# A change to a kernel

A Trainium2 kernel in Tile for eight cores. Each change is traced through the code before it is run; then its result is given, and at the end why.

## The inputs

From the reference program:

~~~python
D_MODEL = 1024
BATCH = 1
SEQ = 2048
DEPTH = 2
N_MIXERS = 2
N_A = (DEPTH + 1) // 2
N_B = DEPTH // 2
WIDTH = 3 * D_MODEL // 2
LRU_HEADS = 12
LRU_BLOCK = WIDTH // LRU_HEADS
CONV_A = 4
CONV_B = 3
LRU_C = 8.0
NORM_EPS = 1e-6
kernel_name = "hybrid_rglru_shortconv_trunk"
_drawn_inputs = setup_float32
def setup_float32(seed: int = 0) -> dict:
    key = jax.random.key(0)
    ks = jax.random.split(key, 16)
    f32 = jnp.float32
    x = jax.random.normal(ks[0], (BATCH, SEQ, D_MODEL), f32)
    norm_g = 1.0 + 0.02 * jax.random.normal(ks[1], (DEPTH, D_MODEL), f32)
    a_w_in = jax.random.normal(ks[2], (N_A, D_MODEL, 2 * WIDTH), f32) * D_MODEL ** -0.5
    a_conv_w = jax.random.normal(ks[3], (N_A, CONV_A, WIDTH), f32) * CONV_A ** -0.5
    a_conv_b = 0.02 * jax.random.normal(ks[4], (N_A, WIDTH), f32)
    a_gate_w = jax.random.normal(ks[5], (N_A, LRU_HEADS, LRU_BLOCK, 2 * LRU_BLOCK), f32) * LRU_BLOCK ** -0.5
    a_gate_b = 0.02 * jax.random.normal(ks[6], (N_A, LRU_HEADS, 2 * LRU_BLOCK), f32)
    a0 = jax.random.uniform(ks[7], (N_A, WIDTH), f32, minval=0.9, maxval=0.999)
    a_lambda = jnp.log(a0) - jnp.log1p(-a0)
    a_w_out = jax.random.normal(ks[8], (N_A, WIDTH, D_MODEL), f32) * WIDTH ** -0.5
    b_w_in = jax.random.normal(ks[9], (N_B, D_MODEL, 4 * WIDTH), f32) * D_MODEL ** -0.5
    b_conv_w = jax.random.normal(ks[10], (N_B, CONV_B, WIDTH), f32) * CONV_B ** -0.5
    b_w_out = jax.random.normal(ks[11], (N_B, WIDTH, D_MODEL), f32) * WIDTH ** -0.5
    final_g = 1.0 + 0.02 * jax.random.normal(ks[12], (D_MODEL,), f32)
    return {"x": x, "norm_g": norm_g, "a_w_in": a_w_in, "a_conv_w": a_conv_w,
            "a_conv_b": a_conv_b, "a_gate_w": a_gate_w, "a_gate_b": a_gate_b,
            "a_lambda": a_lambda, "a_w_out": a_w_out, "b_w_in": b_w_in,
            "b_conv_w": b_conv_w, "b_w_out": b_w_out, "final_g": final_g}
def setup_float32(seed=0):
    import zlib
    import numpy as np
    out = dict(_drawn_inputs(seed))
    spreads = {}
    factors = {'a_gate_b': 8.0, 'final_g': 2.887}
    for name, (base, spread) in spreads.items():
        noise = np.random.default_rng([zlib.crc32(name.encode()), seed]).standard_normal(out[name].shape)
        drawn = base * np.exp(spread * noise) if base else spread * noise
        out[name] = __import__('jax').numpy.asarray(drawn.astype(out[name].dtype))
    for name, factor in factors.items():
        out[name] = (out[name] * factor).astype(out[name].dtype)
    return out
def setup_inputs():
    return {k: jnp.asarray(v).astype(jnp.bfloat16) for k, v in setup_float32(0).items()}
~~~

## The kernel

This version passes the check below. Lines that stand in the diff are not repeated here, as marked.

~~~python
import concourse.bass as bass
import concourse.tile as tile
from concourse import mybir
from concourse.libnrt import (
    PhysicalAddress,
    get_dma_mask_from_physical,
    logical_to_physical_core_id,
)
F32 = mybir.dt.float32
BF = mybir.dt.bfloat16
ALU = mybir.AluOpType
AF = mybir.ActivationFunctionType
ENG = mybir.EngineType
GROUPS = [list(range(8))]
D = 1024
W = 1536
KD = 8
H = 12
P = 128
EPS = 1e-6
NP = 3
def input_shard_spec():
    return {}
def kernel(tc, ins, outs):
    nc = tc.nc
    V, S, G, T, SP = nc.vector, nc.scalar, nc.gpsimd, nc.tensor, nc.sync
    pid = nc.partition_id()
    x = ins["x"][0]
    w_in_a = ins["a_w_in"][0].rearrange("(k p) c -> p k c", p=P)
    w_out_a = ins["a_w_out"][0].rearrange("(k p) c -> p k c", p=P)
    w_in_b = ins["b_w_in"][0].rearrange("(k p) c -> p k c", p=P)
    w_out_b = ins["b_w_out"][0].rearrange("(k p) c -> p k c", p=P)
# ... lines 33 to 39 stand in the diff
        tc.manual_schedule(engines={ENG.PE, ENG.Activation, ENG.SP, ENG.DVE}),
    ):
        def bank(dtype=F32):
            return pp.tile([P, 512 if dtype == F32 else 1024], dtype, name="ps", tag="ps")
        ident = cp.tile([P, P], BF, name="ident")
        G.memset(ident[:], 0.0)
        G.affine_select(
            out=ident[:], in_=ident[:], compare_op=ALU.not_equal, fill=1.0, base=0,
            pattern=[[-1, P]], channel_multiplier=1,
        )
        nhalf = cp.tile([P, 1], F32, name="nhalf")
        V.memset(nhalf[:], -0.5)
# ... lines 52 to 82 stand in the diff
            if t0 is None:
                V.tensor_scalar(ms[:n], ss1, 1.0 / D, EPS, ALU.mult, ALU.add)
            else:
# ... lines 86 to 163 stand in the diff
            c0 = (h % 3) * P
            for k in range(KD):
# ... lines 166 to 179 stand in the diff
            for t in range(2):
# ... lines 181 to 196 stand in the diff
        af = [ap.tile([P, 6, 2], F32, name=f"af{g}") for g in range(2)]
        def emit_aend(g):
            h0, n = 6 * g, 6
            lg = tp.tile([P, 6, 2], F32, name="lg", tag="lg")
            V.scalar_tensor_tensor(
                lg[:], rsum[:, h0 : h0 + n, :], 128.0, spm4[:, h0 : h0 + n].unsqueeze(2).broadcast_to([P, n, 2]), ALU.add, ALU.mult
            )
            S.activation(csend[g][:, 0], lg[:], AF.Exp)
# ... lines 205 to 221 stand in the diff
                inc = cc.remote_dma_broadcast_einops(
                    crecv[g][:], csend[g][:].rearrange("p a h s -> p (a h s)"), remote_sem=rs, repeat="R p f -> S p R f"
                )
                cc.wait_inc(rs, inc, acquire=[crecv[g][:]])
        seq = [ap.tile([P, 2, 6, 17], F32, name=f"seq{g}") for g in range(2)]
        pre = [ap.tile([P, 6, 17], F32, name=f"pre{g}") for g in range(2)]
        for g in range(2):
            V.memset(seq[g][:], 0.0)
        def carry(g):
            h0, n = 6 * g, 6
            rv = crecv[g][:].rearrange("p r (a h s) -> p a h s r", a=2, h=n)
            for q in range(2):
                V.tensor_copy(seq[g][:, q, :, 1:17].rearrange("p h (s r) -> p h s r", s=2), rv[:, q])
            V.tensor_tensor_scan(
                pre[g][:].rearrange("p h c -> p (h c)"), seq[g][:, 0].rearrange("p h c -> p (h c)"),
                seq[g][:, 1].rearrange("p h c -> p (h c)"), 0.0, ALU.mult, ALU.add,
            )
            hin = tp.tile([P, n, 2], F32, name="hin", tag="hin")
            for s in range(2):
# ... lines 241 to 252 stand in the diff
            if 0 <= i - 1 < H:
# ... lines 254 to 270 stand in the diff
            for t in range(2):
                h = 2 * j + t
                for k in range(KD):
                    T.matmul(
                        ps[:, t * 256 : (t + 1) * 256], w_g[h // 3][:, k, (h % 3) * P : (h % 3 + 1) * P],
# ... lines 276 to 299 stand in the diff
            T.matmul(
                ps[:], y, wt[h // 3][:, h % 3, nn * 512 : (nn + 1) * 512],
                start=h == 0, stop=h == H - 1,
            )
        for h in range(6):
            for s in range(2):
                for nn in range(2):
                    mm_out(pso[s][nn], ya[:, h, s * P : (s + 1) * P], w_oa, h, nn)
        for s in range(2):
# ... lines 309 to 336 stand in the diff
        yb = [ap.tile([P, H, P], BF, name=f"yb{s}", tag=f"t{4+s}") for s in range(2)]
        V.memset(vrecv[0][:, 0, :], 0.0)
        def proj(ps, off, which, c, s):
# ... lines 340 to 346 stand in the diff
            for t in range(2):
# ... lines 348 to 355 stand in the diff
            )
        def halo(s):
            G.tensor_copy(vsend[s][:], vt[s][:, :, 128:130])
            with tc.collective(replica_groups=GROUPS, shared_outs=[vrecv[s][:, 1:9, :]], sems=1) as cc:
                (rs,) = cc.sems
                inc = cc.remote_dma_broadcast_einops(
                    vrecv[s][:, 1:9, :], vsend[s][:].rearrange("p h c -> p (h c)"), remote_sem=rs, repeat="R p f -> S p R f"
                )
                cc.wait_inc(rs, inc, acquire=[vrecv[s][:, 1:9, :]])
        def halo_in(s):
            if s == 1:
                V.tensor_copy(vrecv[1][:, 0, :], vrecv[0][:, 8, :])
            V.tensor_copy(
                vt[s][:, :, 0:2],
# ... lines 370 to 376 stand in the diff
        def bgg(s, j):
            ps = bank()
            for t in range(2):
# ... lines 380 to 386 stand in the diff
                yb[s][:, 2 * j : 2 * j + 2, :], sg[:].rearrange("p (t c) -> p t c", t=2),
# ... lines 388 to 426 stand in the diff
            cgxv(0, j)
            if j == 0:
                norm_b1(1)
        halo(0)
        norm_b2(1)
        for j in range(6):
            cgxv(1, j)
            if j == 0:
                halo_in(0)
            for c in range(max(0, 3 * j - 3), min(12, 3 * j)):
                conv_b(0, c)
        halo(1)
        for j in range(6):
            bgg(0, j)
            if j == 0:
                halo_in(1)
            for c in range(max(0, 3 * j - 3), min(12, 3 * j)):
                conv_b(1, c)
        emit_out(0)
        emit_ship(0)
        for j in range(6):
            bgg(1, j)
        emit_out(1)
        emit_ship(1)
~~~

## The check

Each version is built for the chip and then run in the instruction-level simulator with its race detector on. The run must end, and the outputs must be finite and agree with the reference within bounds. A version can fail by a data race, a semaphore race, a deadlock, NaN or inf, wrong values, a read of memory that it has not written, or a refusal by the build. The simulator fills memory that was never written with NaN and refuses most reads of bytes that still belong to an earlier tile. Tile gives a tile its slot at its first write; tiles of one tag take their slots in the order in which the code first writes them, while other ready work may be reordered; a deadlock over slots is found when the kernel is built.

## Change 1, to the kernel above

~~~diff
--- before.py
+++ after.py
@@ -33,7 +33,7 @@
     out = outs[0][0]
     with (
         tc.tile_pool(name="const", bufs=1) as cp,
-        tc.tile_pool(name="wts", bufs=12) as wp,
+        tc.tile_pool(name="wts", bufs=17) as wp,
         tc.tile_pool(name="act", bufs=1) as ap,
         tc.tile_pool(name="tmp", bufs=2) as tp,
         tc.tile_pool(name="psum", bufs=8, space=bass.MemoryType.PSUM) as pp,
@@ -52,31 +52,41 @@
         xs = [ap.tile([P, D], BF, name=f"x{s}") for s in range(2)]
         xh = ap.tile([8, D], BF, name="xh")
         V.memset(xh[:], 0.0)
-        prm = cp.tile([112, P], BF, name="prm")
-        prm2 = cp.tile([36, P], BF, name="prm2")
+        prm_a = cp.tile([64, P], BF, name="prm_a")
+        prm_b = cp.tile([48, P], BF, name="prm_b")
+        prm_c = cp.tile([36, P], BF, name="prm_c")
         fg = cp.tile([P, D], BF, name="fg")
         for s in range(2):
             SP.dma_start(out=xs[s][:], in_=x[bass.ds(pid * 128 + s * 1024, 128), :])
-        SP.dma_start(out=prm[0:48, :], in_=ins["a_conv_w"][0].rearrange("k (h p) -> (k h) p", p=P))
-        S.dma_start(out=xh[4:8, :], in_=x[bass.ds(pid * 128 + 1020, 4), :])
-        S.dma_start(
+        SP.dma_start(
             out=xh[0:4, :], in_=x[bass.ds((pid + 7) % 8 * 128 + 124, 4), :], cond=pid > 0
         )
-        S.dma_start(out=prm[96:112, :], in_=ins["norm_g"].rearrange("l (k p) -> (l k) p", p=P))
-        S.dma_start(out=prm[84:96, :], in_=ins["a_lambda"][0].rearrange("(h p) -> h p", p=P))
-        G.dma_start(out=prm[60:84, :], in_=ins["a_gate_b"][0].rearrange("h (t p) -> (h t) p", p=P))
-        G.dma_start(out=prm[48:60, :], in_=ins["a_conv_b"][0].rearrange("(h p) -> h p", p=P))
-        G.dma_start(out=prm2[:, :], in_=ins["b_conv_w"][0].rearrange("k (h p) -> (k h) p", p=P))
+        S.dma_start(out=xh[4:8, :], in_=x[bass.ds(pid * 128 + 1020, 4), :])
+        S.dma_start(out=prm_a[0:16, :], in_=ins["norm_g"].rearrange("l (k p) -> (l k) p", p=P))
+        G.dma_start(out=prm_a[16:64, :], in_=ins["a_conv_w"][0].rearrange("k (h p) -> (k h) p", p=P))
+        G.dma_start(out=prm_b[36:48, :], in_=ins["a_lambda"][0].rearrange("(h p) -> h p", p=P))
+        G.dma_start(out=prm_b[12:36, :], in_=ins["a_gate_b"][0].rearrange("h (t p) -> (h t) p", p=P))
+        G.dma_start(out=prm_b[0:12, :], in_=ins["a_conv_b"][0].rearrange("(h p) -> h p", p=P))
+        G.dma_start(out=prm_c[:, :], in_=ins["b_conv_w"][0].rearrange("k (h p) -> (k h) p", p=P))
+        def wtile():
+            return wp.tile([P, 3072], BF, name="wt", tag="wt")
         def wchunk(src):
-            t = wp.tile([P, 3072], BF, name="wt", tag="wt")
+            t = wtile()
             SP.dma_start(out=t[:].rearrange("p (k c) -> p k c", k=src.shape[1]), in_=src)
             return t[:].rearrange("p (k c) -> p k c", k=src.shape[1])
+        diag2 = [wtile()[:].rearrange("p (h k c) -> p h k c", h=6, k=4) for _ in range(2)]
+        diag = lambda h: diag2[h // 6][:, h % 6]
         w_xb = [wchunk(w_in_a[:, :, W + 384 * j : W + 384 * (j + 1)]) for j in range(1)]
-        gw = cp.tile([P, H, 256], BF, name="gw")
-        SP.dma_start(out=gw[:], in_=ins["a_gate_w"][0].rearrange("h i o -> i h o"))
+        gw = wchunk(ins["a_gate_w"][0].rearrange("h i o -> i h o"))
         w_xb += [wchunk(w_in_a[:, :, W + 384 * j : W + 384 * (j + 1)]) for j in range(1, 4)]
         w_g = [wchunk(w_in_a[:, :, 384 * j : 384 * (j + 1)]) for j in range(4)]
         w_oa = [wchunk(w_out_a[:, 3 * j : 3 * j + 3, :]) for j in range(4)]
+        w_b = {}
+        def load_b12(j):
+            w_b[1, j] = wchunk(w_in_b[:, :, W + 384 * j : W + 384 * (j + 1)])
+            w_b[2, j] = wchunk(w_in_b[:, :, 2 * W + 384 * j : 2 * W + 384 * (j + 1)])
+        for j in range(2):
+            load_b12(j)
         def finish_rms(t0, ss1, n):
             ms = tp.tile([P, 1], F32, name="ms", tag="ms", bufs=3)
             iv = tp.tile([P, 1], F32, name="iv", tag="iv", bufs=3)
@@ -86,78 +96,82 @@
                 V.scalar_tensor_tensor(ms[:n], ss1, 1.0 / D, t0, ALU.mult, ALU.add)
             G.tensor_tensor(iv[:n], ms[:n], nhalf[:n], ALU.pow)
             return iv
-        junk = ap.tile([P, D], BF, name="junk")
-        junk2 = ap.tile([P, D], BF, name="junk2")
         def stat():
             return tp.tile([P, 1], F32, name="ss", tag="ss", bufs=6)
         warm = bank(BF)
-        for i in range(24):
+        for i in range(32):
             T.transpose(warm[:, 0:P], ident[:], ident[:])
-        hT = ap.tile([P, KD, 2, 132], BF, name="hT")
+        hT = ap.tile([P, KD, 2, 132], BF, name="hT", tag="hT")
         hrow = [ap.tile([n, D], BF, name=f"hr{i}", tag=f"hr{i}") for i, n in enumerate((P, P, 8))]
         st0, st1, st2 = stat(), stat(), stat()
-        S.activation(junk[:], xs[0][:], AF.Square, accum_out=st0[:])
-        V.scalar_tensor_tensor(junk2[:], xs[1][:], 1.0, xs[1][:], ALU.mult, ALU.mult, accum_out=st1[:])
-        S.activation(junk[:8], xh[:], AF.Square, accum_out=st2[:8])
+        S.activation(hrow[0][:], xs[0][:], AF.Square, accum_out=st0[:])
+        V.scalar_tensor_tensor(hrow[1][:], xs[1][:], 1.0, xs[1][:], ALU.mult, ALU.mult, accum_out=st1[:])
+        S.activation(hrow[2][:], xh[:], AF.Square, accum_out=st2[:8])
         iv0 = finish_rms(None, st0[:], P)
         iv1 = finish_rms(None, st1[:], P)
+        V.tensor_scalar(hrow[0][:], xs[0][:], iv0[:], None, ALU.mult)
         iv2 = finish_rms(None, st2[:8], 8)
-        V.tensor_scalar(hrow[0][:], xs[0][:], iv0[:], None, ALU.mult)
         V.tensor_scalar(hrow[1][:], xs[1][:], iv1[:], None, ALU.mult)
         V.tensor_scalar(hrow[2][:], xh[:], iv2[:8], None, ALU.mult)
-        pt = cp.tile([P, 112], F32, name="pt")
-        pt2 = cp.tile([P, 36], F32, name="pt2")
+        pt = cp.tile([P, 148], F32, name="pt")
         psp = bank(BF)
-        T.transpose(psp[:, 0:112], prm[:, :], ident[0:112, 0:112])
-        T.transpose(psp[:, 128:164], prm2[:, :], ident[0:36, 0:36])
-        V.tensor_copy(pt[:], psp[:, 0:112])
-        V.tensor_copy(pt2[:], psp[:, 128:164])
-        cba = lambda h: pt[:, 48 + h : 49 + h]
-        ng = lambda l, k: pt[:, 96 + 8 * l + k : 97 + 8 * l + k]
-        cwb = lambda h, k: pt2[:, k * 12 + h : k * 12 + h + 1]
-        psts = [bank(BF) for _ in range(3)]
+        T.transpose(psp[:, 0:64], prm_a[:, :], ident[0:64, 0:64])
+        V.tensor_copy(pt[:, 0:64], psp[:, 0:64])
+        ng = lambda l, k: pt[:, 8 * l + k : 8 * l + k + 1]
+        cba = lambda h: pt[:, 64 + h : 65 + h]
+        cwb = lambda h, k: pt[:, 112 + k * 12 + h : 113 + k * 12 + h]
+        psts = [bank(BF) for _ in range(4)]
+        trow = lambda k: psts[k // 4 * 2 + k % 2][:, (k % 4 // 2) * 264 : (k % 4 // 2 + 1) * 264]
         for s in range(3):
             for k in range(KD):
-                o = psts[k // 3][:, (k % 3) * 264 : (k % 3 + 1) * 264].rearrange("p (s c) -> p s c", s=2)
+                o = trow(k).rearrange("p (s c) -> p s c", s=2)
                 if s < 2:
                     T.transpose(o[:, s, 4:132], hrow[s][:, k * P : (k + 1) * P], ident[:])
                 else:
                     T.transpose(o[:, :, 0:4], hrow[2][:, k * P : (k + 1) * P], ident[0:8, 0:8])
         for k in range(KD):
-            src = psts[k // 3][:, (k % 3) * 264 : (k % 3 + 1) * 264]
             dst = hT[:, k].rearrange("p s c -> p (s c)")
             if k % 2 == 0:
-                V.tensor_scalar(dst, src, ng(0, k), None, ALU.mult)
+                V.tensor_scalar(dst, trow(k), ng(0, k), None, ALU.mult)
             else:
-                S.activation(dst, src, AF.Copy, scale=ng(0, k))
+                S.activation(dst, trow(k), AF.Copy, scale=ng(0, k))
+        psq = bank(BF)
+        T.transpose(psq[:, 0:48], prm_b[:, :], ident[0:48, 0:48])
+        T.transpose(psq[:, 48:84], prm_c[:, :], ident[0:36, 0:36])
+        V.tensor_copy(pt[:, 64:148], psq[:, 0:84])
         gbh = cp.tile([P, 24], F32, name="gbh")
-        V.tensor_scalar(gbh[:], pt[:, 60:84], 0.5, None, ALU.mult)
+        V.tensor_scalar(gbh[:], pt[:, 76:100], 0.5, None, ALU.mult)
         sp = cp.tile([P, H], F32, name="sp")
-        S.activation(sp[:], pt[:, 84:96], AF.Softplus, scale=-1.0)
+        S.activation(sp[:], pt[:, 100:112], AF.Softplus, scale=-1.0)
         sp2 = cp.tile([P, H], F32, name="sp2")
         spm4 = cp.tile([P, H], F32, name="spm4")
         V.tensor_scalar(sp2[:], sp[:], 2.0, None, ALU.mult)
         V.tensor_scalar(spm4[:], sp[:], -4.0, None, ALU.mult)
-        diag = cp.tile([P, H, 4, P], BF, name="diag")
-        cw_hk = pt[:, 0:48].rearrange("p (k h) -> p h k", k=4)
+        cw_hk = pt[:, 16:64].rearrange("p (k h) -> p h k", k=4)
+        ones = cp.tile([P, 1], F32, name="ones")
+        V.memset(ones[:], 1.0)
         def emit_diag(h0, n):
             for h in range(h0, h0 + n):
                 G.affine_select(
-                    out=diag[:, h], in_=cw_hk[:, h].unsqueeze(2).broadcast_to([P, 4, P]),
+                    out=diag(h), in_=cw_hk[:, h].unsqueeze(2).broadcast_to([P, 4, P]),
                     compare_op=ALU.is_equal, fill=0.0, base=0, pattern=[[0, 4], [-1, P]], channel_multiplier=1,
                 )
-        u = ap.tile([P, H, 256], BF, name="u", tag="t3")
-        ig = ap.tile([P, H, 256], BF, name="ig", tag="t2")
-        a = ap.tile([P, H, 2, 128], F32, name="a", tag="t6")
-        tz = ap.tile([P, H, 256], BF, name="tz", tag="t0")
-        st = ap.tile([P, H, 256], BF, name="st", tag="t1")
-        bt = ap.tile([P, H, 2, 128], BF, name="bt", tag="t4")
-        sil = ap.tile([P, H, 256], BF, name="sil", tag="t5")
-        ya = ap.tile([P, H, 256], BF, name="ya")
+        def big(name, tag):
+            return ap.tile([P, 3120], BF, name=name, tag=tag)
+        def big_a(name, tag):
+            return big(name, tag)[:, 0:3072].rearrange("p (h c) -> p h c", h=H)
+        u = big_a("u", "t0")
+        ig = big_a("ig", "t1")
+        tz = big_a("tz", "t2")
+        st = tz
+        bt = big_a("bt", "t3").rearrange("p h (s c) -> p h s c", s=2)
+        sil = big_a("sil", "t4")
+        ya = sil
+        a = ap.tile([P, 4096], F32, name="a", tag="t6")[:, 0:3072].rearrange("p (h s c) -> p h s c", h=H, s=2)
         rsum = ap.tile([P, H, 2], F32, name="rsum")
         f2 = lambda t, j: t[:, 2 * j : 2 * j + 2]
         fl = lambda v: v.rearrange("p h c -> p (h c)") if len(v.shape) == 3 else v.rearrange("p h s c -> p (h s c)")
-        xbs, rt = {}, {}
+        xbs, rt, it, l1 = {}, {}, {}, {}
         def emit_xb(h):
             ps = bank()
             wt = w_xb[h // 3]
@@ -166,14 +180,14 @@
                 T.matmul(ps[:, 0:264], wt[:, k, c0 : c0 + P], hT[:, k].rearrange("p s c -> p (s c)"), start=k == 0, stop=k == KD - 1)
             xbs[h] = tp.tile([P, 2, 132], BF, name="xbs", tag="xbs", bufs=3)
             dst = xbs[h][:].rearrange("p s c -> p (s c)")
-            if h < 2:
+            if h < 3:
                 S.activation(dst, ps[:, 0:264], AF.Copy)
             else:
                 V.tensor_copy(dst, ps[:, 0:264])
         def emit_conv(h):
             ps = bank()
             for k in range(4):
-                T.matmul(ps[:, 0:256], diag[:, h, k, :], xbs[h][:, :, k + 1 : k + 129], start=k == 0, stop=k == 3)
+                T.matmul(ps[:, 0:256], diag(h)[:, k, :], xbs[h][:, :, k + 1 : k + 129], start=k == 0, stop=k == 3)
             V.tensor_scalar(u[:, h, :], ps[:, 0:256], cba(h), None, ALU.add)
         def emit_gates(h):
             ps = bank()
@@ -181,16 +195,24 @@
                 T.matmul(ps[:, t * 256 : (t + 1) * 256], gw[:, h, t * P : (t + 1) * P], u[:, h, :], start=True, stop=True)
             if h % 2 == 0:
                 rt[h // 2] = tp.tile([P, 2, 2, 128], F32, name="rt", tag="rt", bufs=2)
+                it[h // 2] = tp.tile([P, 2, 256], F32, name="it", tag="it", bufs=3)
             r2 = rt[h // 2][:, h % 2].rearrange("p s c -> p (s c)")
             S.activation(r2, ps[:, 0:256], AF.Tanh, bias=gbh[:, 2 * h : 2 * h + 1], scale=0.5)
-            S.activation(ig[:, h, :], ps[:, 256:512], AF.Tanh, bias=gbh[:, 2 * h + 1 : 2 * h + 2], scale=0.5)
+            S.activation(it[h // 2][:, h % 2], ps[:, 256:512], AF.Tanh, bias=gbh[:, 2 * h + 1 : 2 * h + 2], scale=0.5)
             S.activation(tz[:, h, :], r2, AF.Tanh, scale=sp2[:, h : h + 1], bias=sp2[:, h : h + 1])
             S.activation(a[:, h].rearrange("p s c -> p (s c)"), r2, AF.Exp, scale=spm4[:, h : h + 1], bias=spm4[:, h : h + 1])
-        def emit_pair(j):
-            l1 = tp.tile([P, 2, 2, 64], F32, name="l1", tag="l1")
-            G.tensor_tensor(l1[:], rt[j][:, :, :, 0:64], rt[j][:, :, :, 64:128], ALU.add)
-            V.scalar_tensor_tensor(fl(f2(ig, j)), fl(f2(ig, j)), 1.0, fl(f2(u, j)), ALU.add, ALU.mult)
-            V.tensor_reduce(f2(rsum, j), l1[:], axis=mybir.AxisListType.X, op=ALU.add)
+            if h % 2 == 1:
+                j = h // 2
+                l1[j] = tp.tile([P, 2, 2, 64], F32, name="l1", tag="l1", bufs=3)
+                G.tensor_tensor(l1[j][:], rt[j][:, :, :, 0:64], rt[j][:, :, :, 64:128], ALU.add)
+                if j < 4:
+                    i1 = tp.tile([P, 512], BF, name="i1", tag="hf", bufs=3)
+                    G.tensor_scalar(i1[:], fl(it[j][:]), ones[:], ones[:], ALU.mult, ALU.add)
+                    G.tensor_tensor(fl(f2(ig, j)), i1[:], fl(f2(u, j)), ALU.mult)
+        def emit_red(j):
+            V.tensor_reduce(f2(rsum, j), l1[j][:], axis=mybir.AxisListType.X, op=ALU.add)
+        def emit_ig(j):
+            V.scalar_tensor_tensor(fl(f2(ig, j)), fl(it[j][:]), 1.0, fl(f2(u, j)), ALU.add, ALU.mult)
         CF = 6 * 4
         crecv = [ap.tile([P, 8, CF], F32, name=f"crecv{g}") for g in range(2)]
         csend = [ap.tile([P, 2, 6, 2], F32, name=f"csend{g}") for g in range(2)]
@@ -205,17 +227,21 @@
         def emit_sqrt(g):
             for j in range(NP * g, NP * g + NP):
                 S.activation(fl(f2(st, j)), fl(f2(tz, j)), AF.Sqrt, scale=0.25)
-        def chain1(j):
-            g = j // NP
-            o = 2 * j - 6 * g
-            pm = tp.tile([P, 512], BF, name="pm", tag="pm")
-            V.scalar_tensor_tensor(pm[:], fl(f2(a, j)), 1.0, fl(f2(st, j)), ALU.add, ALU.mult)
-            V.tensor_tensor(fl(f2(bt, j)), pm[:], fl(f2(ig, j)), ALU.mult)
+        pms, hls = {}, {}
+        def c1_pm(j):
+            pms[j] = tp.tile([P, 512], BF, name="pm", tag="pm")
+            V.scalar_tensor_tensor(pms[j][:], fl(f2(a, j)), 1.0, fl(f2(st, j)), ALU.add, ALU.mult)
+        def c1_bt(j):
+            g, o = j // NP, 2 * (j % NP)
+            V.tensor_tensor(fl(f2(bt, j)), pms[j][:], fl(f2(ig, j)), ALU.mult)
             V.tensor_copy(af[g][:, o : o + 2], f2(a, j)[:, :, :, 0])
             V.memset(f2(a, j)[:, :, :, 0], 0.0)
-            hl = tp.tile([P, 2, 2, 128], F32, name="hl", tag="hl", bufs=1)
-            V.tensor_tensor_scan(fl(hl[:]), fl(f2(a, j)), fl(f2(bt, j)), 0.0, ALU.mult, ALU.add)
-            V.tensor_copy(csend[g][:, 1, o : o + 2, :], hl[:, :, :, 127])
+        def c1_scan(j):
+            hls[j] = tp.tile([P, 2, 2, 128], F32, name="hl", tag="hl", bufs=1)
+            V.tensor_tensor_scan(fl(hls[j][:]), fl(f2(a, j)), fl(f2(bt, j)), 0.0, ALU.mult, ALU.add)
+        def c1_end(j):
+            g, o = j // NP, 2 * (j % NP)
+            V.tensor_copy(csend[g][:, 1, o : o + 2, :], hls[j][:, :, :, 127])
         def exchange(g):
             with tc.collective(replica_groups=GROUPS, shared_outs=[crecv[g][:]], sems=1) as cc:
                 (rs,) = cc.sems
@@ -241,12 +267,22 @@
                 V.tensor_copy(hin[:, :, s : s + 1], pre[g][:, :, bass.ds(pid + 8 * s, 1)])
             V.tensor_tensor(hin[:], hin[:], af[g][:], ALU.mult)
             V.tensor_tensor(bt[:, h0 : h0 + n, :, 0], bt[:, h0 : h0 + n, :, 0], hin[:], ALU.add)
+        hf = {}
         def chain2(j):
-            hf = tp.tile([P, 512], BF, name="hf", tag="hf")
-            V.tensor_tensor_scan(hf[:], fl(f2(a, j)), fl(f2(bt, j)), 0.0, ALU.mult, ALU.add)
-            V.tensor_tensor(fl(f2(ya, j)), hf[:], fl(f2(sil, j)), ALU.mult)
+            hf[j] = tp.tile([P, 512], BF, name="hf", tag="hf", bufs=3)
+            V.tensor_tensor_scan(hf[j][:], fl(f2(a, j)), fl(f2(bt, j)), 0.0, ALU.mult, ALU.add)
+        def emit_y(eng, j):
+            eng.tensor_tensor(fl(f2(ya, j)), hf[j][:], fl(f2(sil, j)), ALU.mult)
         emit_diag(0, 12)
-        bg = []
+        extra = {
+            5: [(emit_red, 0)],
+            7: [(emit_red, 1)],
+            9: [(emit_red, 2), (emit_aend, 0)],
+            10: [(c1_pm, 0), (c1_bt, 0), (c1_pm, 1)],
+            11: [(c1_scan, 0), (c1_bt, 1)],
+            12: [(c1_pm, 2), (c1_end, 0), (c1_scan, 1)],
+            13: [(c1_bt, 2), (c1_end, 1), (c1_scan, 2), (c1_end, 2)],
+        }
         for i in range(H + 2):
             if i < H:
                 emit_xb(i)
@@ -254,17 +290,19 @@
                 emit_conv(i - 1)
             if 0 <= i - 2 < H:
                 emit_gates(i - 2)
-            if i - 3 > 0 and (i - 3) % 2 == 1:
-                emit_pair((i - 3) // 2)
             if i - 2 == 5:
                 emit_sqrt(0)
-            if i == 9:
-                emit_aend(0)
-            if i >= 10 and i - 10 < NP:
-                chain1(i - 10)
+            for f, arg in extra.get(i, []):
+                f(arg)
         exchange(0)
-        emit_pair(5)
+        emit_red(3)
+        emit_ig(4)
+        emit_red(4)
+        carry(0)
+        chain2(0)
+        emit_red(5)
         emit_aend(1)
+        emit_ig(5)
         emit_sqrt(1)
         for j in range(6):
             ps = bank()
@@ -276,24 +314,39 @@
                         hT[:, k, :, 4:132], start=k == 0, stop=k == KD - 1,
                     )
             S.activation(fl(f2(sil, j)), ps[:], AF.Silu)
-        w_b = {}
+        for j in (1, 2):
+            chain2(j)
+        for j in range(3):
+            emit_y(G, j)
+        c1_pm(3)
+        c1_bt(3)
+        c1_pm(4)
+        c1_scan(3)
+        c1_bt(4)
+        c1_pm(5)
+        c1_end(3)
+        c1_scan(4)
+        c1_bt(5)
+        c1_end(4)
+        c1_scan(5)
+        c1_end(5)
+        exchange(1)
+        carry(1)
+        chain2(3)
+        chain2(4)
+        emit_y(V, 3)
+        chain2(5)
+        emit_y(V, 4)
+        emit_y(V, 5)
+        fence = cp.tile([1, 8], F32, name="fence")
+        SP.dma_start(out=fence[:], in_=crecv[1][0:1, 7, 0:8])
+        for j in range(2, 4):
+            load_b12(j)
         for j in range(4):
-            w_b[1, j] = wchunk(w_in_b[:, :, W + 384 * j : W + 384 * (j + 1)])
-            w_b[2, j] = wchunk(w_in_b[:, :, 2 * W + 384 * j : 2 * W + 384 * (j + 1)])
-        for j in range(4):
+            w_b[3, j] = wchunk(w_in_b[:, :, 3 * W + 384 * j : 3 * W + 384 * (j + 1)])
             w_b[0, j] = wchunk(w_in_b[:, :, 384 * j : 384 * (j + 1)])
-            w_b[3, j] = wchunk(w_in_b[:, :, 3 * W + 384 * j : 3 * W + 384 * (j + 1)])
         w_ob = [wchunk(w_out_b[:, 3 * j : 3 * j + 3, :]) for j in range(4)]
         SP.dma_start(out=fg[:], in_=ins["final_g"][:].unsqueeze(0).broadcast_to([P, D]))
-        carry(0)
-        for j in range(3, 6):
-            chain1(j)
-        exchange(1)
-        for j in range(3):
-            chain2(j)
-        carry(1)
-        for j in range(3, 6):
-            chain2(j)
         x1 = [ap.tile([P, D], F32, name=f"x1_{s}") for s in range(2)]
         pso = [[bank() for _ in range(2)] for _ in range(2)]
         def mm_out(ps, y, wt, h, nn):
@@ -309,28 +362,39 @@
             for h in range(6, 12):
                 for nn in range(2):
                     mm_out(pso[s][nn], ya[:, h, s * P : (s + 1) * P], w_oa, h, nn)
-        hT2 = [ap.tile([P, KD, P], BF, name=f"hT2_{s}") for s in range(2)]
-        def residual_stats(ps, src, dst):
-            sa, sb, t0 = stat(), stat(), stat()
-            V.tensor_tensor(dst[:, 0:512], ps[0][:], src[:, 0:512], ALU.add)
-            S.activation(junk[:, 0:512], dst[:, 0:512], AF.Square, accum_out=sa[:])
-            V.tensor_tensor(dst[:, 512:1024], ps[1][:], src[:, 512:1024], ALU.add)
-            S.activation(junk[:, 512:1024], dst[:, 512:1024], AF.Square, accum_out=sb[:])
-            V.tensor_scalar(t0[:], sa[:], 1.0 / D, EPS, ALU.mult, ALU.add)
-            return finish_rms(t0[:], sb[:], P)
+        hT2 = ap.tile([P, 2, KD, 132], BF, name="hT2", tag="hT")
+        def residual_stats(ps, src, dst, junk, gain=None):
+            ssq = [stat(), stat()]
+            t0 = stat()
+            for nn in range(2):
+                sl = slice(nn * 512, (nn + 1) * 512)
+                V.tensor_tensor(dst[:, sl], ps[nn][:], src[:, sl], ALU.add)
+                S.activation(junk[:, sl], dst[:, sl], AF.Square, accum_out=ssq[nn][:])
+                if gain is not None:
+                    V.tensor_tensor(gain[nn][:], dst[:, sl], fg[:, sl], ALU.mult)
+                if nn == 0:
+                    V.tensor_scalar(t0[:], ssq[0][:], 1.0 / D, EPS, ALU.mult, ALU.add)
+            return finish_rms(t0[:], ssq[1][:], P)
         def norm_b1(s):
-            iv = residual_stats(pso[s], xs[s], x1[s])
-            V.tensor_scalar(hrow[s][:], x1[s][:], iv[:], None, ALU.mult)
+            iv = residual_stats(pso[s], xs[s], x1[s], hrow[s])
+            V.tensor_scalar(hrow[s][:, 0:512], x1[s][:, 0:512], iv[:], None, ALU.mult)
+            S.activation(hrow[s][:, 512:1024], x1[s][:, 512:1024], AF.Copy, scale=iv[:])
         def norm_b2(s):
-            pst = bank(BF)
+            pb = [bank(BF) for _ in range(4)]
+            tr = lambda k: pb[k // 4 * 2 + k % 2][:, (k % 4 // 2) * P : (k % 4 // 2 + 1) * P]
             for k in range(KD):
-                T.transpose(pst[:, k * P : (k + 1) * P], hrow[s][:, k * P : (k + 1) * P], ident[:])
+                T.transpose(tr(k), hrow[s][:, k * P : (k + 1) * P], ident[:])
             for k in range(KD):
                 if k % 2 == 0:
-                    V.tensor_scalar(hT2[s][:, k, :], pst[:, k * P : (k + 1) * P], ng(1, k), None, ALU.mult)
+                    V.tensor_scalar(hT2[:, s, k, 0:P], tr(k), ng(1, k), None, ALU.mult)
                 else:
-                    S.activation(hT2[s][:, k, :], pst[:, k * P : (k + 1) * P], AF.Copy, scale=ng(1, k))
-        vt = [ap.tile([P, H, 130], BF, name=f"vt{s}", tag=f"t{s}") for s in range(2)]
+                    S.activation(hT2[:, s, k, 0:P], tr(k), AF.Copy, scale=ng(1, k))
+        vt2 = big("vt", "t0")
+        cv2 = big("cv", "t1")
+        yb2 = big("yb", "t2")
+        vt = [vt2[:, 1560 * s : 1560 * (s + 1)].rearrange("p (h c) -> p h c", h=H) for s in range(2)]
+        cv = [cv2[:, 1536 * s : 1536 * (s + 1)].rearrange("p (h c) -> p h c", h=H) for s in range(2)]
+        yb = [yb2[:, 1536 * s : 1536 * (s + 1)].rearrange("p (h c) -> p h c", h=H) for s in range(2)]
         vsend = [ap.tile([P, H, 2], BF, name=f"vsend{s}") for s in range(2)]
         vrecv = [ap.tile([P, 9, H * 2], BF, name=f"vrecv{s}") for s in range(2)]
         cv = [ap.tile([P, H, P], BF, name=f"cv{s}", tag=f"t{2+s}") for s in range(2)]
@@ -340,7 +404,7 @@
             for k in range(KD):
                 T.matmul(
                     ps[:, off : off + P], w_b[which, c // 3][:, k, (c % 3) * P : (c % 3 + 1) * P],
-                    hT2[s][:, k, :], start=k == 0, stop=k == KD - 1,
+                    hT2[:, s, k, 0:P], start=k == 0, stop=k == KD - 1,
                 )
         def cgxv(s, j):
             ps = bank()
@@ -348,8 +412,8 @@
                 proj(ps, t * P, 1, 2 * j + t, s)
             for t in range(2):
                 proj(ps, 256 + t * P, 2, 2 * j + t, s)
-            cg = tp.tile([P, 256], BF, name="cg", tag="cg")
-            S.activation(cg[:], ps[:, 0:256], AF.Copy)
+            cg = tp.tile([P, 512], BF, name="cg", tag="pm")[:, 0:256]
+            S.activation(cg, ps[:, 0:256], AF.Copy)
             V.tensor_tensor(
                 vt[s][:, 2 * j : 2 * j + 2, 2:130], cg[:].rearrange("p (t c) -> p t c", t=2),
                 ps[:, 256:512].rearrange("p (t c) -> p t c", t=2), ALU.mult,
@@ -370,7 +434,7 @@
                 vrecv[s][:, bass.ds(pid, 1), :].rearrange("p o (h c) -> p (o h) c", c=2),
             )
         def conv_b(s, c):
-            c1 = tp.tile([P, P], F32, name="c1", tag="c1")
+            c1 = tp.tile([P, 256], F32, name="c1", tag="l1", bufs=3)[:, 0:P]
             S.activation(c1[:], vt[s][:, c, 0:128], AF.Copy, scale=cwb(c, 0))
             V.scalar_tensor_tensor(c1[:], vt[s][:, c, 1:129], cwb(c, 1), c1[:], ALU.mult, ALU.add)
             V.scalar_tensor_tensor(cv[s][:, c, :], vt[s][:, c, 2:130], cwb(c, 2), c1[:], ALU.mult, ALU.add)
@@ -380,7 +444,7 @@
                 proj(ps, 256 + t * P, 3, 2 * j + t, s)
             for t in range(2):
                 proj(ps, t * P, 0, 2 * j + t, s)
-            sg = tp.tile([P, 256], BF, name="sg", tag="sg", bufs=3)
+            sg = tp.tile([P, 512], BF, name="sg", tag="hf", bufs=3)[:, 0:256]
             S.activation(sg[:], ps[:, 256:512], AF.Silu)
             V.tensor_tensor(sg[:], sg[:], ps[:, 0:256], ALU.mult)
             V.tensor_tensor(
@@ -388,39 +452,38 @@
                 cv[s][:, 2 * j : 2 * j + 2, :], ALU.mult,
             )
         fin = [ap.tile([P, D], BF, name=f"fin{s}", tag=f"hr{s}") for s in range(2)]
-        gat = [ap.tile([P, 8, D], BF, name="gat0", tag="t6")] * 2
+        gat = ap.tile([P, 8, D], BF, name="gat", tag="t6")
         def emit_out(s):
             ps = [bank() for _ in range(2)]
             for nn in range(2):
                 for h in range(H):
                     mm_out(ps[nn], yb[s][:, h, :], w_ob, h, nn)
-            x2 = x1[s]
-            iv = residual_stats(ps, x1[s], x2)
-            for nn in range(2):
-                sl = slice(nn * 512, (nn + 1) * 512)
-                V.tensor_tensor(x2[:, sl], x2[:, sl], fg[:, sl], ALU.mult)
-            for nn in range(2):
-                sl = slice(nn * 512, (nn + 1) * 512)
-                V.tensor_scalar(fin[s][:, sl], x2[:, sl], iv[:], None, ALU.mult)
+            xg = [tp.tile([P, 512], F32, name=f"xg{nn}", tag="it", bufs=3) for nn in range(2)]
+            iv = residual_stats(ps, x1[s], x1[s], fin[s], gain=xg)
+            V.tensor_scalar(fin[s][:, 0:512], xg[0][:], iv[:], None, ALU.mult)
+            S.activation(fin[s][:, 512:1024], xg[1][:], AF.Copy, scale=iv[:])
+        SENDERS = (1, 2, 3, 4, 5, 6, 7)
         def emit_ship(s):
-            buf = gat[s]
-            with tc.collective(replica_groups=GROUPS, shared_outs=[buf[:]], sems=1, alternate_barrier_sems=True) as cc:
-                (rs,) = cc.sems
+            with tc.collective(replica_groups=GROUPS, shared_outs=[gat[:]], sems=8, alternate_barrier_sems=True) as cc:
                 for arm in tc.SwitchCoreId([ENG.Pool]):
                     me = arm.logical % 8
+                    if me == 0:
+                        cc.wait_entry_barrier(synchronizes=[gat[:, 0]])
+                        for r in SENDERS:
+                            cc.wait_inc(cc.sems[r], 8, acquire=[gat[:, r]])
+                        continue
                     root = logical_to_physical_core_id(arm.logical - me, arm.node_id_4, trn_type="TRN2")
                     pa = PhysicalAddress.from_phys(root, node_id=arm.node_id_4)
                     mask = get_dma_mask_from_physical(arm.pa.phys, root)
                     es = [e for e in range(16) if mask >> e & 1][:8]
                     cc.remote_dma(
-                        buf[:, me, :], fin[s][:], remote_sem=rs, pid=pa.pnc, routing_id=pa.rid,
+                        gat[:, me, :], fin[s][:], remote_sem=cc.sems[me], pid=pa.pnc, routing_id=pa.rid,
                         dma_engine_mask=sum(1 << e for e in es),
                     )
-                    if me == 0:
-                        cc.wait_inc(rs, 64, acquire=[buf[:]])
-            SP.dma_start(
-                out=out[s * 1024 : (s + 1) * 1024, :].rearrange("(r p) d -> p r d", p=P), in_=buf[:], cond=pid < 1
-            )
+            rows = out[s * 1024 : (s + 1) * 1024, :].rearrange("(r p) d -> p r d", p=P)
+            SP.dma_start(out=rows[:, 0], in_=fin[s][:], cond=pid < 1)
+            for r in SENDERS:
+                SP.dma_start(out=rows[:, r], in_=gat[:, r], cond=pid < 1)
         norm_b1(0)
         norm_b2(0)
         for j in range(6):
~~~

### Trace

1. The diff, in its order:
 - `wts` goes from 12 to 17 slots.
 - The parameter rows move from `prm`, `prm2` to `prm_a`, `prm_b`, `prm_c`.
 - `diag` and `gw` leave the const pool for tag `wt`. `load_b12(0)` and `load_b12(1)` move up, ahead of the norm.
 - `junk` and `junk2` go, and their outputs land in `hrow` and `fin`. Transposes spread over 4 banks, with a second bank `psq`.
 - `u, ig, tz, bt, sil` become 3120-wide tiles on t0 to t4. `st` aliases `tz`, and `ya` aliases `sil`.
 - `emit_pair` and `chain1` split into pieces run from `extra`, and some gate work moves to `G`.
 - Carry, chain and weight-load order change, and a `fence` DMA is added.
 - `hT2` shares tag `hT`. `vt2`, `cv2`, `yb2` are added. `cg`, `c1`, `sg`, `xg` take older tags.
 - The shipping collective gets 8 semaphores, one per core, and each of the seven senders raises its own.

2. Parameter columns. `prm_a` holds `norm_g` in rows 0–15 and the conv weights in 16–63, and `ng` reads `8*l+k`, at most 15. `prm_b` lands at `pt` columns 64–111: conv bias 64–75, gate bias 76–99, lambda 100–111. `gbh` reads 76:100, and the softplus reads 100:112. `prm_c` lands at 112–147, and `cwb` ends at 112+2*12+11 = 147. Every column has a writer under its new name, so this place closes.

3. Space, in bytes per partition, rounded up to 32.
 - wts: 17*6144 = 104448.
 - const: 256+32+768+2048+608+96+192+32+32 = 4064.
 - act: `xs` 4096, `xh` 2048, `hT` 4224, `hr` 6144, t0–t4 31200, t6 16384, `x1` 8192; small exchange tiles 96+128+1536+192+1664+832+128+896 = 5472; t5 still 3072 because the old `yb` line stays. Together 80832.
 - tmp: 384+1632+4096+6144+3072+3072+128+2048+2048+128 = 22752.
 
 The sum is 212096. The Trainium skill's SBUF page leaves about 208 KiB after the descriptor scratch. It fits by about 700 bytes.

4. Leftover names. After `cv = [cv2[...]]` the old line `cv = [ap.tile([P, H, P], ...tag=f"t{2+s}")...]` still stands, and so does the old `yb` line with t4 and t5. The later assignments win. `cv2` and `yb2` are then never written, so they take no slot. `cv[0]` follows `tz` on t2, `cv[1]` follows `bt` on t3, and `yb[0]` follows `ya` on t4. Their first writes come after the older tiles' last reads in code order. Untidy, yet each reader finds its writer.

5. Ring of tag `wt`. Does every tile get a slot before something that depends on it? The `wtile()` calls for `diag2` come first in the text, but a slot is given at the first write. The first writes, in code order, are:
 - `w_xb[0]`: 1.
 - `gw`: 2.
 - `w_xb[1..3]`: 3–5.
 - `w_g`: 6–9.
 - `w_oa`: 10–13.
 - `load_b12(0)`: 14, 15; `load_b12(1)`: 16, 17.
 - `emit_diag(0, 12)`, lower down: `diag2[0]` is 18, `diag2[1]` is 19.
 
 The 17 slots are gone once `w_b[2, 1]` is loaded. The 18th tile needs one of those 17 released.

6. Which of the 17 can be released before `diag2[0]` is written?
 - `w_xb[0]` serves heads 0, 1, 2 through `w_xb[h // 3]`, so its last reader is the last matmul of `emit_xb(2)`.
 - `gw` is read up to `emit_gates(11)`.
 - `w_xb[1]` is read until `emit_xb(5)`.
 - `w_g`, `w_oa` and `w_b` are read later still.
 
 The earliest release is `w_xb[0]`, after `emit_xb(2)`.

7. The loop `for i in range(H + 2)` on the tensor engine, whose order is fixed by `tc.manual_schedule(engines={ENG.PE, ...})`:
 - i=0: `emit_xb(0)`.
 - i=1: `emit_xb(1)`, then `emit_conv(0)`.
 - i=2: `emit_xb(2)`, `emit_conv(1)`, `emit_gates(0)`.
 
 `emit_conv(0)` has `T.matmul(ps[:, 0:256], diag(h)[:, k, :], ...)` with h=0, which reads `diag2[0]`. It stands ahead of `emit_xb(2)` on that engine.

8. The cycle. The write of `diag2[0]` by `G.affine_select` waits for the release of `w_xb[0]`. That release waits for `emit_xb(2)`. `emit_xb(2)` stands behind `emit_conv(0)` on the tensor engine. `emit_conv(0)` waits for `diag2[0]`. Can it be escaped? `G` is not in the manual set, so it might run early, since `cw_hk` needs only `pt[:, 16:64]`. But tiles of one tag are first written in code order, so `diag2[0]` cannot overtake `w_b[1, 1]` and `w_b[2, 1]`. A larger count would be needed as well: two tiles beyond 17, with nothing released by i=1. Nothing breaks the cycle.

9. Had the slots been given at the `wtile()` calls, `diag2` would hold 1 and 2, and the last two `load_b12(1)` tiles would wait harmlessly for `w_xb[0]` and its successor. That appears to be the plan of the layout, and the first-write rule defeats it.

10. `G` operands. `affine_select` reads `pt` in SBUF, and `emit_y(G, j)`, `i1` and `l1` are SBUF too. No PSUM operand reaches `G`, which the Trainium skill's PSUM page forbids. This closes.

11. Shipping. Each sender raises its own `cc.sems[me]` over 8 engines, and core 0 waits 8 on each of the seven. Core 0 writes its own rows straight from `fin[s]`. `gat[:, 0]` is not read, and counts match producers. This closes as far as the printed lines go.

12. Weighing. Space, parameter columns, leftover names and shipping hold. The cycle in step 8 does not depend on timing, since the order on the tensor engine and the first-write order are both fixed. It is met while the kernel is built, before any value is computed. The forecast is a deadlock over the slots of tag `wt`.

Verdict before the run: it deadlocks (chance of passing: 8 in 100).

### Result

The version deadlocked.

~~~text
concourse.bass_interp.DeadlockException: Deadlock detected!
Tile wt_143 (needed by I-310, InstTensorScalarAffineSelect from kernel.py::155) is waiting for a slot of tag 'wt' (without tag= or offset=, a tile's tag is its name) of pool 'wts' (bufs=17); all of that tag's slots are held by wt_145, wt_147, wt_149, wt_151, wt_153, wt_155, wt_157, wt_159, wt_161, wt_163, wt_165, wt_167, wt_169, wt_171, wt_173, wt_175, wt_177.
If the tiles on a line above must be live at the same time, raise bufs= for their tag or give some of them another tag.
Core 0, ins I-316, InstTensorScalarAffineSelect from kernel.py::155 deadlocked waiting for instruction I-310, InstTensorScalarAffineSelect from kernel.py::155 to start in instruction I-316
Core 0, ins I-317, InstTensorScalarAffineSelect from kernel.py::155 deadlocked waiting for instruction I-310, InstTensorScalarAffineSelect from kernel.py::155 to start in instruction I-317
Core 0, ins I-345, InstMatmult from kernel.py::190 deadlocked waiting for instruction I-310, InstTensorScalarAffineSelect from kernel.py::155 to complete in instruction I-345
Core 0, ins I-346, InstMatmult from kernel.py::190 deadlocked waiting for instruction I-310, InstTensorScalarAffineSelect from kernel.py::155 to complete in instruction I-346
Core 0, ins I-346, InstMatmult from kernel.py::190 deadlocked waiting for instruction I-345, InstMatmult from kernels/kernel
~~~

## Trying a fix

Steps 5 to 8 already found this fault. In the message `wt_143` is `diag2[0]`, wanted by the affine select I-310; its 17 holders, `wt_145` through `wt_177`, are the loads ending with `load_b12(1)`, and I-345 is the matmul waiting for it. The message is cut after I-346. Both diagonals must be written before the ring is full.

~~~diff
--- before.py
+++ after.py
@@ -86,6 +86,4 @@
             w_b[1, j] = wchunk(w_in_b[:, :, W + 384 * j : W + 384 * (j + 1)])
             w_b[2, j] = wchunk(w_in_b[:, :, 2 * W + 384 * j : 2 * W + 384 * (j + 1)])
-        for j in range(2):
-            load_b12(j)
         def finish_rms(t0, ss1, n):
             ms = tp.tile([P, 1], F32, name="ms", tag="ms", bufs=3)
@@ -275,4 +273,6 @@
             eng.tensor_tensor(fl(f2(ya, j)), hf[j][:], fl(f2(sil, j)), ALU.mult)
         emit_diag(0, 12)
+        for j in range(2):
+            load_b12(j)
         extra = {
             5: [(emit_red, 0)],
~~~

Thirteen loads and two diagonals take 15 slots, and `load_b12(0)` fills 17. `load_b12(1)` then needs two releases, `w_xb[0]` after `emit_xb(2)` and `w_xb[1]` after `emit_xb(5)`; neither depends on those loads, and the next SP transfer is the later fence. Space stays at 212096 bytes of about 212,800. The remaining risk is a second fault in the leftover `cv` and `yb` tiles, the tight space or the new shipping collective, which the deadlock could have hidden. Chance of passing: 77 in 100.

The patched version passed the check.

The run confirms that the deadlock is gone and nothing it hid fails the check; it was not run on a chip. The patch cures the fault for the check. It gives up the early place of four loads, though moving only `load_b12(1)` would leave both diagonals slots 16 and 17. "Both diagonals must be written before the ring is full" is too strong: `diag2[1]`, first read by `emit_conv(6)`, could follow `w_xb[0]`.

## Why change 1 failed

The rule that decides the case stands under the check: a tile takes its slot at its first write, and tiles of one tag are first written in code order. The `wtile()` calls therefore reserve nothing for `diag2`. In the original kernel `diag` had its own place in the const pool, so no weight load could take its memory and its writes waited for no weight tile to be released.

On a chip. The build stops while the instructions are being ordered, so no program exists and nothing reaches a chip.

The trace in hindsight. The forecast was right, and by the right cause; steps 5 to 8 decided it.

Step 8 says "A larger count would be needed as well: two tiles beyond 17". There are two more tiles, but one more slot breaks this cycle: `diag2[0]` would take the 18th, and `diag2[1]`, first read by `emit_conv(6)` at i=7, could follow `w_xb[0]`, freed after `emit_xb(2)` at i=2 (not run). By the sum in step 3, that slot's 6144 bytes would exceed the roughly 700 left.

The patched version keeps the space sum, the leftover `cv` and `yb` lines and the shipping code, so its pass settles those doubts for the simulator.

To carry over. When buffers move into a shared weight tag, list the tiles by first write, not by the `tile()` call, and check that a slot for each tile past the last slot can come free without waiting behind an instruction that reads that tile. A load written earlier in the code takes a slot that a later-written tile may need.
